# A change to a kernel

A Trainium2 kernel in raw Bass. Each change is traced through the code before it is run; then its result is given, and at the end why.

## The inputs

From the reference program:

~~~python
D_MODEL = 1024
BATCH = 1
SEQ = 256
DEPTH = 1
HEAD_DIM = 64
DIL_GROUPS = ((128, 1), (512, 4), (2048, 16))
DIL_HEADS = 4
DIL_WIDTH = len(DIL_GROUPS) * DIL_HEADS * HEAD_DIM
DIL_OUT = DIL_HEADS * HEAD_DIM
SWA_Q_HEADS = 16
SWA_KV_HEADS = 2
SWA_REP = SWA_Q_HEADS // SWA_KV_HEADS
SWA_WINDOW = 128
SWA_Q_WIDTH = SWA_Q_HEADS * HEAD_DIM
SWA_KV_WIDTH = SWA_KV_HEADS * HEAD_DIM
N_ALIBI_HEADS = SWA_Q_HEADS + len(DIL_GROUPS) * DIL_HEADS
ATTN_BLOCK = 128
SPLIT_SIZES = (DIL_WIDTH, DIL_WIDTH, DIL_WIDTH, SWA_Q_WIDTH, SWA_KV_WIDTH, SWA_KV_WIDTH, D_MODEL, D_MODEL)
SPLIT_POINTS = tuple(sum(SPLIT_SIZES[:i + 1]) for i in range(len(SPLIT_SIZES) - 1))
IN_COLS = sum(SPLIT_SIZES)
N_EXPERTS = 32
TOP_K = 4
D_FF = 1024
SWIGLU_LIMIT = 7.0
SWIGLU_ALPHA = 1.702
MOE_BLOCK = 128
LN_EPS = 1e-5
DEEPNORM_ALPHA = (2 * DEPTH) ** 0.25
DEEPNORM_BETA = (8 * DEPTH) ** -0.25
NEG_INF = -1e30
DEPTH_2 = 2
GRID_W = 64
CTX_LEN = 256
N_MIXERS = 2
CHUNK = 128
A_HEADS = 8
def setup_inputs(seed=0):
    out = dict(first_inputs(seed))
    for name, value in second_inputs(seed + 1).items():
        if name != "x":
            out[name + "_2"] = value
    return out
def setup_inputs(seed=0):
    import zlib
    import numpy as np
    out = dict(_drawn_inputs(seed))
    spreads = {}
    factors = {'sinks': 4.695,
     'b_gate': 6.561,
     'b_up': 8.0,
     'b_down': 4.538,
     'ctx_2': 4.363,
     'c_ctx_2': 5.753,
     'b_mod_2': 4.662,
     'a_norm_g_2': 27.799,
     'a_norm_b_2': 30.034,
     'a_b_s_2': 35.668,
     'b_w_gate_2': 4.322,
     'b_gate_bias_2': 8.0,
     'b_gn_g_2': 64.0}
    for name, (base, spread) in spreads.items():
        noise = np.random.default_rng([zlib.crc32(name.encode()), seed]).standard_normal(out[name].shape)
        drawn = base * np.exp(spread * noise) if base else spread * noise
        out[name] = __import__('jax').numpy.asarray(drawn.astype(out[name].dtype))
    for name, factor in factors.items():
        out[name] = (out[name] * factor).astype(out[name].dtype)
    return out
~~~

## The kernel

This version passes the check below. Parts that the changes do not touch are left out, as marked.

~~~python
from contextlib import ExitStack
import numpy as np
import concourse.bass as bass
from concourse import mybir
F32 = mybir.dt.float32
U32 = mybir.dt.uint32
I32 = mybir.dt.int32
ALU = mybir.AluOpType
ACT = mybir.ActivationFunctionType
AX = mybir.AxisListType
P = 128
D = 1024
KT = D // P
T = 256
TT = T // P
# ... lines 16 to 29 left out
ALPHA2 = 4.0 ** 0.25
SHIFT1, SCALE1, GATE1, SHIFT2, SCALE2, GATE2 = range(6)
PH, PK, NKEY = 8, 16, 128
GH, DK, DV, RANK, TAU = 4, 128, 256, 16, 16.0
# ... lines 34 to 36 left out
NSLOT = 6
# ... lines 38 to 48 left out
            def _(sp):
                for name in names:
                    sp.sem_clear(self.sems[name])
# ... lines 52 to 54 left out
    def up(self, ins, name, by=1):
# ... lines 56 to 58 left out
class Chain:
    def __init__(self, marks, eng, name):
        self.marks, self.eng, self.name = marks, eng, name
    def __call__(self, ins, name=None):
        name = name or self.name
        value = self.marks.up(ins, name)
        self.eng.wait_ge(self.marks(name), value)
# ... lines 66 to 68 left out
    def plan(self, names, banks):
        table = {}
        for i, name in enumerate(names):
            bank = banks[i % len(banks)]
            table[name] = (bank, self.used[bank])
            self.used[bank] += 1
        return table
    def wait_free(self, pe, where):
        bank, nth = where
        if nth:
            pe.wait_ge(self.marks(f"bank_free{bank}"), nth)
    def fill(self, ins, where):
        ins.then_inc(self.marks(f"bank_full{where[0]}"), 1)
    def wait_full(self, eng, where):
        eng.wait_ge(self.marks(f"bank_full{where[0]}"), where[1] + 1)
    def free(self, ins, where):
        ins.then_inc(self.marks(f"bank_free{where[0]}"), 1)
    def free_chained(self, eng, ins, where):
        ins.then_inc(self.marks(f"bank_free{where[0]}"), 1)
        eng.wait_ge(self.marks(f"bank_free{where[0]}"), where[1] + 1)
# ... lines 89 to 92 left out
        for n, (name, _, _) in enumerate(chunks):
# ... lines 94 to 104 left out
    def wait(self, pe, name, i=0):
        n = self.at[name] + i
        pe.wait_ge(self.marks(f"chunk_in{n % NSLOT}"), 16 * (n // NSLOT + 1))
        return self.mem[:, n % NSLOT, :].rearrange("p (k j) -> p k j", k=KT)
    def used(self, ins, name, i=0):
        ins.then_inc(self.marks(f"chunk_used{(self.at[name] + i) % NSLOT}"), 1)
def products(nc, out, pairs):
    for i, (lhs, rhs) in enumerate(pairs):
        last = nc.tensor.matmul(out, lhs, rhs, start=i == 0, stop=i == len(pairs) - 1)
    return last
# ... lines 115 to 118 left out
        self.ring = sb("ring", [P, NSLOT, SLOT])
        self.arena = sb("arena", [P, 16384])
        self.H = sb("H", [P, 4, D])
        self.X = sb("X", [P, 4, D])
# ... lines 123 to 130 left out
        self.count = sb("count", [1, 2], I32)
        self.norms, self.rows_sent = 0, 0
        self.ps = ctx.enter_context(nc.psum_tensor("ps", [P, 8, 512], F32))
    def const(self, name):
        a, n = CONST_AT[name]
        return self.consts[:, a:a + n]
    def part(self, start, *dims):
        size = int(np.prod(dims))
        flat = self.arena[:, start:start + size]
        names = "abcd"[:len(dims)]
        if len(dims) == 1:
            return flat
        return flat.rearrange(f"p ({' '.join(names)}) -> p {' '.join(names)}",
                              **{n: d for n, d in zip(names, dims)})
# ... lines 145 to 166 left out
    for block, (at, nk) in enumerate(((0, 128), (128, 256))):
# ... lines 168 to 170 left out
        for kind, s in enumerate(seen):
            out[:, kind, at:at + nk] = np.where(s, -d, FAR)
    return out
def attention(nc, d, m, M, banks, ring):
# ... lines 175 to 179 left out
    tmp = m.part(15360, 2, T)
    rows = m.H[:, :, :].rearrange("p a b -> p (a b)")
# ... lines 182 to 186 left out
    X = m.X
    ident = m.const("ident")
# ... lines 189 to 198 left out
    bias = m.part(15872, 512)
# ... lines 200 to 202 left out
    mods = banks.plan([("mod", i) for i in range(n_mod)], [7])
    gm = banks.plan([("m", i) for i in range(KT)], [0, 1, 2, 3])
    gx = banks.plan([("x", i) for i in range(4)], [4, 5, 6, 7])
    with nc.Block() as block:
        @block.gpsimd
        def _(pool):
            for i in range(n_mod):
                pool.wait_ge(M("mod_staged"), i + 1)
                for g in range(4):
                    col = (4 * (i % (n_mod // 2)) + g) * 512
                    pool.dma_start(d["mod"][i // (n_mod // 2), :, col:col + 512], stage[32 * g:32 * g + 2, i % 2, :])\
                        .then_inc(M(f"mod_out{i % 2}"), 16)
            for i in range(2):
                pool.wait_ge(M(f"mod_out{i}"), 64 * (n_mod // 2))
        @block.sync
        def _(sp):
            sp.dma_start(xT, d["xT"]).then_inc(M("xT_in"), 16)
            ring.load(sp, 2)
            sp.dma_start(m.consts[:, :], d["consts"]).then_inc(M("consts_in"), 16)
            sp.dma_start(dist, d["dist"]).then_inc(M("dist_in"), 16)
            sp.dma_start(sinks, d["sinks"].to_broadcast([P, 16])).then_inc(M("dist_in"), 16)
            sp.dma_start(c, d["c"]).then_inc(M("c_in"), 16)
            sp.dma_start(bias[0:4 * n_mod, :], d["b_mod"]).then_inc(M("c_in"), 16)
            sp.dma_start(X[:, 0:TT, :], d["x"].rearrange("(t p) c -> p t c", p=P)).then_inc(M("x_in"), 16)
            ring.load(sp, ring.upto("w_out", 2))
# ... lines 228 to 447 left out
        def _(dve):
# ... lines 449 to 508 left out
            for i in range(KT):
                where = gm["m", i]
                banks.wait_full(dve, where)
                ins = nc.vector.tensor_tensor(tmp, m.ps[:, where[0], :].rearrange("p (a b) -> p a b", a=2), both[:, :, i, :], ALU.mult)
# ... lines 513 to 516 left out
            for i in range(4):
                half, t = i // 2, i % 2
# ... lines 519 to 521 left out
                ins = nc.vector.scalar_tensor_tensor(out=part, in0=part, scalar=ALPHA1, in1=m.ps[:, where[0], :], op0=ALU.mult, op1=ALU.add)
# ... lines 523 to 527 left out
def norm_dve(nc, dve, step, m, M, x, n, out=None):
    out = x if out is None else out
    width = x.shape[-1]
    pieces = max(1, width // 512)
    for i in range(pieces):
        piece = x[:, i * 512:(i + 1) * 512] if pieces > 1 else x
        step(nc.vector.bn_stats(m.stats[:, 16 + 6 * i:22 + 6 * i], piece))
    step(nc.vector.bn_aggr(stat(m, "mv"), m.stats[:, 16:16 + 6 * pieces]))
    step(nc.vector.tensor_scalar(stat(m, "var"), m.stats[:, 29:30], EPS, None, ALU.add), "variance_ready")
    dve.wait_ge(M("std_ready"), n)
    step(nc.vector.reciprocal(stat(m, "rstd"), stat(m, "std")))
    step(nc.vector.tensor_scalar(out, x, m.stats[:, 28:29], stat(m, "rstd"), ALU.subtract, ALU.mult))
def norm_act(nc, act, m, M, n):
    act.wait_ge(M("variance_ready"), n)
# ... lines 542 to 551 stand in the diff
# ... lines 552 to 575 left out
        self.hT = m.part(2048, 4, 2, SLOTS)
# ... lines 577 to 580 left out
    n0 = m.norms
# ... lines 582 to 586 left out
        def _(sp):
            load_rows(sp, M, m, [d["lns"][i:i + 1, :] for i in range(4)])
            for dst, src in ((x.router, d["router_w"]), (x.router_b[0:1, :], d["router_b"]), (x.b_gate[0:NE, :], d["b_gate"]),
                             (x.b_up[0:NE, :], d["b_up"]), (x.b_down[0:NE, :], d["b_down"])):
                sp.dma_start(dst, src).then_inc(M("router_in"), 16)
            ring.load(sp, ring.at["moe"] + NSLOT)
            sp.dma_start(m.X[:, 2:4, :], d["ctx"].rearrange("(t p) c -> p t c", p=P)).then_inc(M("ctx_in"), 16)
            sp.wait_ge(M("ctx_in"), 16)
# ... lines 595 to 629 left out
        def _(act):
            for t in range(TT):
                norm_act(nc, act, m, M, n0 + t + 1)
            for i in range(4):
                t, half = i // 2, i % 2
                where = turn["t", i]
                banks.wait_full(act, where)
                ins = nc.scalar.activation(x.yT[:, 4 * half:4 * half + 4, t * P:(t + 1) * P],
                                           m.ps[:, where[0], :].rearrange("p (k c) -> p k c", k=4), ACT.Copy)
                banks.free_chained(act, ins, where)
                act.sem_inc(M("yT_ready"), 1)
            for t in range(TT):
                act.wait_ge(M("top_ready"), t + 1)
                nc.scalar.activation(x.exp[:, 0:TOPK], x.exp[:, 0:TOPK], ACT.Exp).then_inc(M("top_exp"), 1)
# ... lines 644 to 692 left out
def moe(nc, d, m, M, banks, ring):
# ... lines 694 to 698 left out
    n0 = m.norms
# ... lines 700 to 705 left out
    def at(p, e, base=0):
# ... lines 707 to 711 left out
    def picked(p, e, base=0):
        return e + base if p == 0 else (p - 1) * (NE + 1) + e + base
    def overflow(eng, body):
        count = eng.value_load(m.count[0:1, 0:1], min_val=0, max_val=T)
# ... lines 716 to 718 left out
    with nc.Block() as block:
# ... lines 720 to 796 left out
                        last = nc.tensor.transpose(m.ps[:, 6, j * P:(j + 1) * P], x.h[:, j * P:(j + 1) * P], m.const("ident"))
# ... lines 798 to 802 left out
                        last = nc.tensor.matmul(m.ps[:, 4, t * P:(t + 1) * P], x.weigh[:, t, :], m.const("ident"), start=True, stop=True)
# ... lines 804 to 841 left out
        def _(dve):
# ... lines 843 to 851 left out
                nc.vector.tensor_copy(x.select[0:NE, :], m.const("ident")[0:NE, bass.ds(e, 1)].to_broadcast([NE, SLOTS]))\
# ... lines 853 to 891 left out
            for t in range(TT):
                X = m.X[:, t, :]
# ... lines 894 to 898 left out
def mod_row(d, layer, stream, which):
    return d["mod"][layer, stream:stream + 1, which * D:(which + 1) * D]
def modulate(nc, d, m, M, banks, ring, layer, scale, shift, tiles):
    hT = m.part(0, KT, tiles * P)
    plan = banks.plan([(t, n) for t in range(tiles) for n in range(2)], list(range(8)))
    base = M.n.get("h_ready_now", 0)
    with nc.Block() as block:
        @block.sync
        def _(sp):
            load_rows(sp, M, m, [mod_row(d, layer, s, w) for s in range(tiles // 2) for w in (scale, shift)])
            if (layer, scale) == (1, SCALE1):
                ring.load(sp, ring.at["b_w_in"] + NSLOT)
        @block.vector
        def _(dve):
# ... lines 913 to 976 stand in the diff
    u = m.part(4096, tiles, D)
    v = m.part(8192, tiles, D)
    w_s = m.H[:, 0, :].rearrange("p (h c) -> p h c", h=8)
# ... lines 980 to 996 stand in the diff
            for n in range(4):
                w = ring.wait(pe, "a_w_in", n)
# ... lines 999 to 1003 left out
                pe.wait_ge(M(f"bank_full{where[0]}"), where[1] + 1)
                pe.sem_inc(M(f"chunk_used{(ring.at['a_w_in'] + n) % NSLOT}"), 1)
# ... lines 1006 to 1016 left out
            for t in range(tiles):
                pe.wait_ge(M("gated_ready"), t + 1)
                for n in range(2):
                    where = turned[t, n]
                    banks.wait_free(pe, where)
                    for k in range(4):
                        c = (4 * n + k) * P
# ... lines 1024 to 1038 stand in the diff
                where = z[n, t]
# ... lines 1040 to 1051 left out
            for t in range(tiles):
                for n in range(2):
                    where = turned[t, n]
                    banks.wait_full(act, where)
                    ins = nc.scalar.activation(hT[:, 4 * n:4 * n + 4, t * P:(t + 1) * P],
# ... lines 1057 to 1066 stand in the diff
                V = v[:, t, :]
                norm_dve(nc, dve, step, m, M, V, n0 + t + 1)
                step(nc.vector.tensor_tensor(V, V, row(m, 0), ALU.mult))
                step(nc.vector.tensor_tensor(V, V, row(m, 1), ALU.add), "v_normed")
            for t in range(tiles):
                dve.wait_ge(M("z_ready"), 3 * tiles + t + 1)
                for n in range(2):
                    where = mixed[t, n]
                    banks.wait_full(dve, where)
                    half = slice(n * 512, (n + 1) * 512)
                    bias = b_s[:, 4 * n:4 * n + 4].rearrange("p (h c) -> p h c", c=1).to_broadcast([P, 4, P])
                    ins = nc.vector.tensor_tensor(tmp[:, half].rearrange("p (h c) -> p h c", h=4),
# ... lines 1079 to 1094 stand in the diff
    groups = [(t, p, i) for t in range(tiles) for i in range(2) for p in range(2)]
    sc = banks.plan(groups, [4, 5, 6, 7])
    L = f"_{layer}"
    with nc.Block() as block:
        @block.sync
        def _(sp):
            sp.dma_start(keys, d["keys"][layer]).then_inc(M("keys_in"), 16)
            ring.load(sp, ring.at[f"w_q{layer}"] + 2 + NSLOT - FREE_SLOTS)
        @block.tensor
        def _(pe):
            for h in range(PH):
                if h % 4 == 0:
                    w = ring.wait(pe, f"w_q{layer}", h // 4)
# ... lines 1108 to 1127 left out
        def _(act):
            for h in range(PH):
                where = q["q", h]
                banks.wait_full(act, where)
                banks.free_chained(act, nc.scalar.activation(qT[:, h, :], m.ps[:, where[0], 0:tok], ACT.Copy), where)
                act.sem_inc(M("qT_ready" + L), 1)
            by_pair = out[:, 0:tiles * PAIRS * SCORES].rearrange("p (i a k) -> p i a k", a=2, k=SCORES // 2)
            for t, p, i in groups:
                where = sc[t, p, i]
                banks.wait_full(act, where)
                pair = t * PAIRS + 2 * i
                banks.free(nc.scalar.activation(by_pair[:, pair:pair + 2, p, :], m.ps[:, where[0], :].rearrange("p (i k) -> p i k", i=2),
                                                ACT.Copy), where)
        @block.vector
        def _(dve):
            at = tiles * PAIRS * SCORES
            dve.wait_ge(M("qT_ready" + L), PH)
            nc.vector.memset(out[:, at:at + SCORES], 0.0).then_inc(M("list_ended"), 1)
            dve.wait_ge(M("list_ended"), layer + 1)
class Search:
    def __init__(self, nc, dve, m, M, total):
        self.nc, self.dve, self.m, self.M, self.n, self.total = nc, dve, m, M, 0, total
        at = (4 * PAIRS + 1) * SCORES
        def part(size):
            nonlocal at
            at += size
            return pair_scores(m)[:, at - size:at]
# ... lines 1155 to 1159 left out
        self.sums = part(2 * PK * PK)
# ... lines 1161 to 1169 left out
        for ins in instructions:
# ... lines 1171 to 1173 left out
    def stage(self, n, scores_at, exp_count):
        v = self.nc.vector
        s, rest, best, best_at, top, top_at = self.s, self.rest, self.best, self.best_at, self.top, self.top_at
        sums = self.sums.rearrange("p (h k) -> p h k", h=2)
# ... lines 1178 to 1211 left out
        elif n in (14, 15):
            half, rows_ = n - 14, 2 * PK
# ... lines 1214 to 1221 left out
        elif n == 16:
            z3 = self.z.rearrange("p (a h o) -> p a h o", a=2, o=1)
            self.each([v.tensor_copy(self.z[:, 0:2], top[:, :, 0])])
            v.tensor_tensor(top, top, z3[:, 0, :, :].to_broadcast([P, 2, PK]), ALU.subtract).then_inc(self.M("peer_top"), 1)
# ... lines 1226 to 1233 left out
        elif n == 19:
            self.each([v.scalar_tensor_tensor(out=self.m.idx, in0=self.found[:, 0, :], scalar=float(NKEY), in1=self.found[:, 1, :],
                                              op0=ALU.mult, op1=ALU.add)])
# ... lines 1237 to 1243 stand in the diff
    sums = banks.plan([(t, n) for t in range(tiles) for n in range(2)], list(range(2 * tiles)))
# ... lines 1245 to 1250 stand in the diff
                with pool.Fori(0, pairs) as i:
                    for hh in range(2):
                        done = i * 2 * PK + ((first + t) * slots + hh * PK)
                        pool.wait_ge(M("idx_ready"), i * 2 + ((first + t) * PH + layer + hh + 1))
                        for lot in range(PK // LOT):
                            for table, bufs, free, arrived in ((d[f"u{layer}"], u_buf, "u_free", "u_in"),
                                                               (d[f"v{layer}"], v_buf, "v_free", "v_in")):
                                for j in range(LOT):
                                    k = lot * LOT + j
                                    b = k % BUFS
                                    pool.wait_ge(M(free), done + k + 1)
# ... lines 1262 to 1265 left out
        def _(dve):
# ... lines 1267 to 1272 left out
            for n in range(SEARCH_END + 1):
                head.stage(n, slice(0, SCORES), searched + 1)
# ... lines 1275 to 1281 stand in the diff
                    def stage(n):
                        following.stage(n, bass.ds(i * SCORES + (t * PAIRS + 1) * SCORES, SCORES), i + (done + 1))
                    for hh in range(2):
                        for k in range(PK):
                            b = k % BUFS
                            dve.wait_ge(M(f"u_in{b}"), arrivals(t, i, hh, k))
                            nc.vector.scalar_tensor_tensor(out=u_buf[b], in0=u_buf[b], scalar=1.0, in1=m.H[:, t, :], op0=ALU.mult,
                                                           op1=ALU.mult, accum_out=m.dots[:, k:k + 1]).then_inc(M("u_free"), 1)
# ... lines 1290 to 1299 left out
                            if k == LOT - 1:
                                dve.wait_ge(M("v_free"), i * 2 * PK + ((first + t) * slots + hh * PK + BUFS))
                                nc.vector.tensor_copy(cur[1 - hh], m.idx[:, (1 - hh) * PK:(2 - hh) * PK]).then_inc(M("idx_ready"), 1)
# ... lines 1303 to 1308 stand in the diff
            top = Search(nc, None, m, M, None).top
            def search_exp(count):
                act.wait_ge(M("peer_top"), count)
# ... lines 1312 to 1317 stand in the diff
                            search_exp(i + (searched + t * PAIRS + 2))
                        for k in range(PK):
                            n = (first + t) * slots + hh * PK + k
                            if k % LOT == 0:
                                act.wait_ge(M("u_free"), i * 2 * PK + (n + LOT + BUFS))
                                a = slice(k, k + LOT)
                                nc.scalar.activation(m.act[:, a], m.dots[:, a], ACT.Gelu_apprx_tanh).then_inc(M("gelu_done"), 1)
# ... lines 1325 to 1330 stand in the diff
                pe.sem_inc(M("v_free"), BUFS)
            for t in range(tiles):
                out = [m.ps[:, sums[t, n][0], :] for n in range(2)]
                for n in range(2):
                    banks.wait_free(pe, sums[t, n])
# ... lines 1336 to 1346 left out
                            last.then_inc(M("v_free"), 1)
# ... lines 1348 to 1354 stand in the diff
    k_end = m.part(0, tiles, 2, GH * DK)
    v = m.part(4096, tiles, D)
# ... lines 1357 to 1360 left out
    yT = m.part(0, KT, T)
    H = m.H[:, :, :].rearrange("p a b -> p (a b)")
    qT = H[:, 0:1024].rearrange("p (h t) -> p h t", h=GH)
    kT = H[:, 1024:2048].rearrange("p (h t) -> p h t", h=GH)
    glT = H[:, 2048:3072].rearrange("p (j t) -> p j t", j=2)
# ... lines 1366 to 1368 left out
    w_gate = X2[:, 256:1280].rearrange("p (j n) -> p j n", j=2)
    E = m.ring[:, 4:6, :].rearrange("p a b -> p (a b)")
    q_in = E[:, 0:2048].rearrange("p (j h t) -> p j h t", j=2, h=GH)
    k_in = E[:, 2048:4096].rearrange("p (j h t) -> p j h t", j=2, h=GH)
    S = E[:, 4096:5120].rearrange("p (j b e) -> p j b e", j=2, b=2)
    att = E[:, 5120:6144].rearrange("p (b c) -> p b c", b=2)
    decay = E[:, 6144:6208]
    ab = E[:, 6208:7232].rearrange("p (b c) -> p b c", b=2)
# ... lines 1377 to 1388 stand in the diff
    outs = banks.plan([("o", h) for h in range(GH)], [0, 1])
# ... lines 1390 to 1392 left out
    for h in range(GH):
        for s in range(7):
            for j in range(2):
# ... lines 1396 to 1401 stand in the diff
            sp.dma_start(w_gl, d["b_w_gl"]).then_inc(M("gla_in"), 16)
# ... lines 1403 to 1408 stand in the diff
            for j in range(2):
                where = proj["gl", j]
                banks.wait_free(pe, where)
# ... lines 1412 to 1417 stand in the diff
                if kind in ("kT", "qT"):
                    for half in range(2):
# ... lines 1420 to 1425 left out
                if n + 1 == len(jobs) or jobs[n + 1][1] != chunk:
                    pe.wait_ge(M(f"bank_full{where[0]}"), where[1] + 1)
# ... lines 1428 to 1440 stand in the diff
                    where = cums["b", j, i]
# ... lines 1442 to 1452 left out
                    banks.fill(nc.tensor.matmul(m.ps[:, where[0], :], m.const(("after", "before")[j]), g[:, t, j, :], start=True, stop=True), where)
# ... lines 1454 to 1462 left out
            def scores(h):
                where = atts["att", h]
                banks.wait_free(pe, where)
                for j in range(2):
                    for t in range(TT):
                        cols = slice(t * P, (t + 1) * P)
# ... lines 1469 to 1503 left out
            for t in range(TT):
                pe.wait_ge(M("y_gla"), t + 1)
                for n in range(2):
                    where = turned[t, n]
                    banks.wait_free(pe, where)
                    for c in range(4):
                        at = (4 * n + c) * P
# ... lines 1511 to 1525 stand in the diff
            for j in range(2):
                where = proj["gl", j]
# ... lines 1528 to 1535 stand in the diff
                func, scale = ACT.Copy, 1.0
                if kind == "k":
# ... lines 1538 to 1542 left out
                else:
                    dst = (kT if kind == "kT" else qT)[:, 2 * i:2 * i + 2, :].rearrange("p a b -> p (a b)")
# ... lines 1545 to 1556 stand in the diff
# ... lines 1557 to 1583 left out
            for t in range(TT):
                for n in range(2):
                    where = turned[t, n]
                    banks.wait_full(act, where)
                    ins = nc.scalar.activation(yT[:, 4 * n:4 * n + 4, t * P:(t + 1) * P],
# ... lines 1589 to 1611 stand in the diff
                    step(nc.vector.tensor_tensor(dst[:, j, 2 * i:2 * i + 2, :].rearrange("p a b -> p (a b)"),
                                                 src[:, 2 * i:2 * i + 2, :].rearrange("p a b -> p (a b)"), ab[:, sign, :], ALU.mult), "in_ready")
# ... lines 1614 to 1617 left out
            def masked(h):
# ... lines 1619 to 1624 left out
                for j in range(2):
                    part = a[:, j * T:(j + 1) * T].rearrange("p (t i) -> p t i", t=TT)
                    mask = m.const(("fwd", "bwd")[j]).rearrange("p (o i) -> p o i", o=1).to_broadcast([P, TT, P])
                    ins = nc.vector.tensor_tensor(part, part, mask, ALU.mult)
# ... lines 1629 to 1633 left out
            for h in range(GH):
                if h + 1 < GH:
                    masked(h + 1)
                for s in range(7):
                    for j in range(2):
# ... lines 1639 to 1648 left out
                        else:
                            col = (j * GH + h) * 8 + 2 * t + c
                            ins = nc.vector.scalar_tensor_tensor(out=new, in0=S[:, j, (s - 1) % 2, :], scalar=decay[:, col:col + 1], in1=kv_,
# ... lines 1652 to 1659 left out
                banks.free_chained(dve, nc.vector.memset(m.stats[:, 40:41], 0.0), where)
            dve.wait_ge(M("gla_in"), 48)
# ... lines 1662 to 1668 stand in the diff
        m = Memory(nc, ctx)
        d = dict(d, mod=nc.dram_tensor("mod_rows", [2, 2, 6 * D], F32, kind="Internal").ap())
        M = Marks(nc, ctx)
        banks = Banks(M)
# ... lines 1673 to 1684 left out
        ring = Ring(M, m.ring, chunks)
        attention(nc, d, m, M, banks, ring)
        route(nc,d,m,M,banks,ring)
# ... lines 1688 to 1706 stand in the diff
# ... lines 1707 to 1772 left out
~~~

## The check

Each version is built for the chip and then run in the instruction-level simulator with its race detector on. The run must end, and the outputs must be finite and agree with the reference within bounds. A version can fail by a data race, a semaphore race, a deadlock, NaN or inf, wrong values, a read of memory that it has not written, or a refusal by the build. The simulator fills memory that was never written with NaN and refuses most reads of bytes that still belong to an earlier tile.

## Change 1, to the kernel above

~~~diff
--- before.py
+++ after.py
@@ -542,10 +542,13 @@
     nc.scalar.activation(stat(m, "std"), stat(m, "var"), ACT.Sqrt).then_inc(M("std_ready"), 1)
 def row(m, i):
     return m.part(12288, 4, D)[:, i, :]
-def load_rows(sp, M, m, sources):
+def load_rows(sp, M, m, sources, places=None):
     for i, src in enumerate(sources):
-        sp.dma_start(row(m, i), src.to_broadcast([P, D])).then_inc(M("rows_in"), 16)
+        sp.dma_start(places[i] if places else row(m, i), src.to_broadcast([P, D])).then_inc(M("rows_in"), 16)
     m.rows_sent += 16 * len(sources)
+def residual_rows(d, layer, which, gate, streams):
+    n = 2 * layer + which
+    return [mod_row(d, layer, s, gate) for s in range(streams)] + [d["ln_g"][n:n + 1, :], d["ln_b"][n:n + 1, :]]
 class Experts:
     def __init__(self, m):
         self.yT = m.part(0, KT, T)
@@ -913,64 +916,46 @@
             step = Chain(M, dve, "dve_step")
             dve.wait_ge(M("rows_in"), m.rows_sent)
             for t in range(tiles):
-                step(nc.vector.tensor_tensor(m.H[:, t, :], m.X[:, t, :], row(m, 2 * (t // 2)), ALU.mult))
-                step(nc.vector.tensor_tensor(m.H[:, t, :], m.H[:, t, :], row(m, 2 * (t // 2) + 1), ALU.add), "h_ready_now")
+                modulate_tile(nc, step, m, t, row(m, 2 * (t // 2)), row(m, 2 * (t // 2) + 1))
         @block.tensor
         def _(pe):
             for t in range(tiles):
-                pe.wait_ge(M("h_ready_now"), base + t + 1)
-                for n in range(2):
-                    where = plan[t, n]
-                    banks.wait_free(pe, where)
-                    for k in range(4):
-                        last = nc.tensor.transpose(m.ps[:, where[0], k * P:(k + 1) * P],
-                                                   m.H[:, t, (4 * n + k) * P:(4 * n + k + 1) * P], m.const("ident"))
-                    banks.fill(last, where)
+                turn_h(nc, pe, m, M, banks, plan, t, base + t + 1)
         @block.scalar
         def _(act):
             for t in range(tiles):
-                for n in range(2):
-                    where = plan[t, n]
-                    banks.wait_full(act, where)
-                    ins = nc.scalar.activation(hT[:, 4 * n:4 * n + 4, t * P:(t + 1) * P],
-                                               m.ps[:, where[0], :].rearrange("p (k c) -> p k c", k=4), ACT.Copy)
-                    banks.free(ins, where)
-def residual(nc, d, m, M, banks, sums, layer, gate, which, tiles, out=None):
-    n0 = m.norms
-    m.norms += tiles
-    tmp = m.part(4096, D)
-    base = M.n.get("x_done", 0)
-    with nc.Block() as block:
-        @block.sync
-        def _(sp):
-            load_rows(sp, M, m, [mod_row(d, layer, 0, gate), mod_row(d, layer, tiles // 2 - 1, gate),
-                                 d["ln_g"][2 * layer + which:2 * layer + which + 1, :], d["ln_b"][2 * layer + which:2 * layer + which + 1, :]])
-            if out is not None:
-                view = out.rearrange("a (t p) c -> p (a t) c", p=P)
-                for t in range(tiles):
-                    sp.wait_ge(M("x_done"), base + t + 1)
-                    sp.dma_start(view[:, t, :], m.X[:, t, :]).then_inc(M("stored"), 16)
-                sp.wait_ge(M("stored"), 16 * tiles)
-        @block.scalar
-        def _(act):
-            for t in range(tiles):
-                norm_act(nc, act, m, M, n0 + t + 1)
-        @block.vector
-        def _(dve):
-            step = Chain(M, dve, "dve_step")
-            dve.wait_ge(M("rows_in"), m.rows_sent)
-            for t in range(tiles):
-                X = m.X[:, t, :]
-                for n in range(2):
-                    where = sums[t, n]
-                    banks.wait_full(dve, where)
-                    half = slice(n * 512, (n + 1) * 512)
-                    ins = nc.vector.tensor_tensor(tmp[:, half], m.ps[:, where[0], :], row(m, t // 2)[:, half], ALU.mult)
-                    banks.free_chained(dve, ins, where)
-                step(nc.vector.scalar_tensor_tensor(out=X, in0=X, scalar=ALPHA2, in1=tmp, op0=ALU.mult, op1=ALU.add))
-                norm_dve(nc, dve, step, m, M, X, n0 + t + 1)
-                step(nc.vector.tensor_tensor(X, X, row(m, 2), ALU.mult))
-                step(nc.vector.tensor_tensor(X, X, row(m, 3), ALU.add), "x_done")
+                hT_out(nc, act, m, banks, plan, hT, t)
+def residual_tile(nc, dve, step, m, M, banks, sums, t, n, gate, g, b):
+    X, tmp = m.X[:, t, :], m.H[:, t, :]
+    banks.wait_full(dve, sums[t, 0])
+    banks.wait_full(dve, sums[t, 1])
+    for half in range(2):
+        where = sums[t, half]
+        cols = slice(half * 512, (half + 1) * 512)
+        ins = nc.vector.tensor_tensor(tmp[:, cols], m.ps[:, where[0], :], gate[:, cols], ALU.mult)
+        banks.free_chained(dve, ins, where)
+    step(nc.vector.scalar_tensor_tensor(out=X, in0=X, scalar=ALPHA2, in1=tmp, op0=ALU.mult, op1=ALU.add))
+    norm_dve(nc, dve, step, m, M, X, n)
+    step(nc.vector.tensor_tensor(X, X, g, ALU.mult))
+    step(nc.vector.tensor_tensor(X, X, b, ALU.add), "x_done")
+def modulate_tile(nc, step, m, t, scale, shift):
+    step(nc.vector.tensor_tensor(m.H[:, t, :], m.X[:, t, :], scale, ALU.mult))
+    step(nc.vector.tensor_tensor(m.H[:, t, :], m.H[:, t, :], shift, ALU.add), "h_ready_now")
+def turn_h(nc, pe, m, M, banks, plan, t, count):
+    pe.wait_ge(M("h_ready_now"), count)
+    for n in range(2):
+        where = plan[t, n]
+        banks.wait_free(pe, where)
+        for k in range(4):
+            last = nc.tensor.transpose(m.ps[:, where[0], k * P:(k + 1) * P],
+                                       m.H[:, t, (4 * n + k) * P:(4 * n + k + 1) * P], m.const("ident"))
+        banks.fill(last, where)
+def hT_out(nc, act, m, banks, plan, hT, t):
+    for n in range(2):
+        where = plan[t, n]
+        banks.wait_full(act, where)
+        banks.free(nc.scalar.activation(hT[:, 4 * n:4 * n + 4, t * P:(t + 1) * P],
+                                        m.ps[:, where[0], :].rearrange("p (k c) -> p k c", k=4), ACT.Copy), where)
 def chunk_mlp(nc, d, m, M, banks, ring):
     tiles = 4
     hT = m.part(0, KT, tiles * P)
@@ -980,17 +965,26 @@
     b_s = m.H[:, 1, 0:8]
     tmp = m.H[:, 2, :]
     n0 = m.norms
-    m.norms += tiles
+    m.norms += 2 * tiles
+    ends = [m.part(8192 + i * D, D) for i in range(4)]
+    mods = [m.part(12288 + i * D, D) for i in range(4)]
+    new_hT = m.part(4096, KT, tiles * P)
+    norm_rows = m.rows_sent + 32
+    base = M.n.get("h_ready_now", 0)
     z = banks.plan([(n, t) for n in range(4) for t in range(tiles)], list(range(8)))
     mixed = banks.plan([(t, n) for t in range(tiles) for n in range(2)], list(range(8)))
     turned = banks.plan([(t, n) for t in range(tiles) for n in range(2)], list(range(8)))
     sums = banks.plan([(t, n) for t in range(tiles) for n in range(2)], list(range(8)))
+    back = banks.plan([(t, n) for t in range(tiles) for n in range(2)], list(range(8)))
     with nc.Block() as block:
         @block.sync
         def _(sp):
             sp.dma_start(w_s, d["a_w_s"]).then_inc(M("mlp_in"), 16)
             sp.dma_start(b_s, d["a_b_s"]).then_inc(M("mlp_in"), 16)
             load_rows(sp, M, m, [d["a_norm"][i:i + 1, :] for i in range(2)])
+            sp.wait_ge(M("gated_ready"), tiles)
+            load_rows(sp, M, m, residual_rows(d, 0, 0, GATE1, 2), ends)
+            load_rows(sp, M, m, [mod_row(d, 0, s, w) for s in range(2) for w in (SCALE2, SHIFT2)], mods)
             ring.load(sp, ring.at["w_q0"] + 2 + NSLOT - FREE_SLOTS)
         @block.tensor
         def _(pe):
@@ -1024,15 +1018,20 @@
                         last = nc.tensor.transpose(m.ps[:, where[0], k * P:(k + 1) * P], u[:, t, c:c + P], m.const("ident"))
                     banks.fill(last, where)
             pe.wait_ge(M("gatedT_ready"), 2 * tiles)
-            for n in range(2):
-                w = ring.wait(pe, "a_w_out", n)
-                for t in range(tiles):
+            w = [ring.wait(pe, "a_w_out", n) for n in range(2)]
+            for t in range(tiles):
+                for n in range(2):
                     where = sums[t, n]
                     banks.wait_free(pe, where)
-                    last = products(nc, m.ps[:, where[0], :], [(hT[:, k, t * P:(t + 1) * P], w[:, k, :]) for k in range(KT)])
+                    last = products(nc, m.ps[:, where[0], :], [(hT[:, k, t * P:(t + 1) * P], w[n][:, k, :]) for k in range(KT)])
                     banks.fill(last, where)
-                pe.wait_ge(M(f"bank_full{where[0]}"), where[1] + 1)
+                if t >= 2:
+                    turn_h(nc, pe, m, M, banks, back, t - 2, base + t - 1)
+            for n in range(2):
+                pe.wait_ge(M(f"bank_full{sums[tiles - 1, n][0]}"), sums[tiles - 1, n][1] + 1)
                 pe.sem_inc(M(f"chunk_used{(ring.at['a_w_out'] + n) % NSLOT}"), 1)
+            for t in range(tiles - 2, tiles):
+                turn_h(nc, pe, m, M, banks, back, t, base + t + 1)
         @block.scalar
         def _(act):
             def gelu(n, t):
@@ -1057,10 +1056,16 @@
                                                m.ps[:, where[0], :].rearrange("p (k c) -> p k c", k=4), ACT.Copy)
                     banks.free_chained(act, ins, where)
                     act.sem_inc(M("gatedT_ready"), 1)
+            for t in range(tiles):
+                norm_act(nc, act, m, M, n0 + tiles + t + 1)
+                if t >= 2:
+                    hT_out(nc, act, m, banks, back, new_hT, t - 2)
+            for t in range(tiles - 2, tiles):
+                hT_out(nc, act, m, banks, back, new_hT, t)
         @block.vector
         def _(dve):
             step = Chain(M, dve, "dve_step")
-            dve.wait_ge(M("rows_in"), m.rows_sent)
+            dve.wait_ge(M("rows_in"), norm_rows)
             dve.wait_ge(M("mlp_in"), 32)
             for t in range(tiles):
                 dve.wait_ge(M("z_ready"), tiles + t + 1)
@@ -1079,16 +1084,21 @@
                                                   m.ps[:, where[0], :].rearrange("p (h c) -> p h c", h=4), bias, ALU.add)
                     banks.free_chained(dve, ins, where)
                 step(nc.vector.tensor_tensor(u[:, t, :], u[:, t, :], tmp, ALU.mult), "gated_ready")
-    return sums
+            dve.wait_ge(M("rows_in"), m.rows_sent)
+            for t in range(tiles):
+                residual_tile(nc, dve, step, m, M, banks, sums, t, n0 + tiles + t + 1, ends[t // 2], ends[2], ends[3])
+                modulate_tile(nc, step, m, t, mods[2 * (t // 2)], mods[2 * (t // 2) + 1])
 PAIRS = PH // 2
 SCORES = 4 * NKEY
-FREE_SLOTS = 3
+FREE_SLOTS = 4
+def peer_rows(m):
+    return [m.ring[:, NSLOT - FREE_SLOTS, i * D:(i + 1) * D] for i in range(4)]
 def pair_scores(m):
-    return m.ring[:, NSLOT - FREE_SLOTS:, :].rearrange("p a b -> p (a b)")
+    return m.ring[:, NSLOT - FREE_SLOTS + 1:, :].rearrange("p a b -> p (a b)")
 def scores(nc, d, m, M, banks, ring, layer, tiles):
     tok = tiles * P
-    hT = m.part(0, KT, tok)
-    qT = m.part(4096, PH, tok)
+    hT = m.part(4096, KT, tok)
+    qT = m.part(0, PH, tok)
     keys = m.part(8192, NKEY)
     out = pair_scores(m)
     q = banks.plan([("q", h) for h in range(PH)], [0, 1, 2, 3])
@@ -1237,7 +1247,12 @@
 SEARCH_END = 19
 SEARCH_STEPS = 1 + 4 * 5 + 2 + 2 * 5 + 4 + 6 + 1 + 2 + 1 + 1
 BUFS, LOT = 8, 4
-def peer(nc, d, m, M, banks, layer, tiles, first):
+def peer(nc, d, m, M, banks, layer, tiles, first, out_dram=None):
+    n0 = m.norms
+    m.norms += tiles
+    streams = tiles // 2
+    rows = peer_rows(m)
+    x_base = M.n.get("x_done", 0)
     u_buf = [m.part(b * D, D) for b in range(BUFS)]
     v_buf = [m.part((BUFS + b) * D, D) for b in range(BUFS)]
     cur = [m.cur_idx[:, 0:PK], m.cur_idx[:, PK:2 * PK]]
@@ -1245,6 +1260,15 @@
     pairs = PH // 2
     slots = PH * PK
     with nc.Block() as block:
+        @block.sync
+        def _(sp):
+            load_rows(sp, M, m, residual_rows(d, layer, 1, GATE2, streams), rows)
+            if out_dram is not None:
+                view = out_dram.rearrange("a (t p) c -> p (a t) c", p=P)
+                for t in range(tiles):
+                    sp.wait_ge(M("x_done"), x_base + t + 1)
+                    sp.dma_start(view[:, t, :], m.X[:, t, :]).then_inc(M("stored"), 16)
+                sp.wait_ge(M("stored"), 16 * tiles)
         @block.gpsimd
         def _(pool):
             for t in range(tiles):
@@ -1275,7 +1299,13 @@
             nc.vector.tensor_copy(m.wts[:, 0:2 * PK], m.wts[:, 2 * PK:4 * PK]).then_inc(M("wts_moved"), 1)
             nc.vector.tensor_copy(cur[0], m.idx[:, 0:PK]).then_inc(M("idx_ready"), 1)
             dve.wait_ge(M("wts_moved"), searched + 1)
+            dve.wait_ge(M("rows_in"), m.rows_sent)
+            step = Chain(M, dve, "dve_step")
+            def finish(t):
+                residual_tile(nc, dve, step, m, M, banks, sums, t, n0 + t + 1, rows[t // 2], rows[streams], rows[streams + 1])
             for t in range(tiles):
+                if t:
+                    finish(t - 1)
                 with dve.Fori(0, pairs) as i:
                     done = searched + t * PAIRS + 1
                     following = Search(nc, dve, m, M, lambda n: i * SEARCH_STEPS + (done * SEARCH_STEPS + n))
@@ -1303,6 +1333,7 @@
                     dve.wait_ge(M("act_ready"), i * (2 * PK // LOT) + ((first + t + 1) * slots // LOT - (pairs - 1) * 2 * PK // LOT))
                     nc.vector.tensor_copy(m.wts[:, 0:2 * PK], m.wts[:, 2 * PK:4 * PK]).then_inc(M("wts_moved"), 1)
                     dve.wait_ge(M("wts_moved"), i + (done + 1))
+            finish(tiles - 1)
         @block.scalar
         def _(act):
             searched = first * PAIRS + layer
@@ -1312,6 +1343,8 @@
                 nc.scalar.activation(top, top, ACT.Exp).then_inc(M("peer_exp"), 1)
             search_exp(searched + 1)
             for t in range(tiles):
+                if t:
+                    norm_act(nc, act, m, M, n0 + t)
                 with act.Fori(0, pairs) as i:
                     for hh in range(2):
                         if hh == 1:
@@ -1325,6 +1358,7 @@
                                 act.wait_ge(M("act_ready"), i * (2 * PK // LOT) + (n // LOT + 1))
                             act.wait_ge(M("v_free"), i * 2 * PK + (n - 3 + BUFS))
                             nc.scalar.activation(m.diag[k % 4], m.const("ident"), ACT.Copy, scale=m.act[:, k:k + 1]).then_inc(M("diag_ready"), 1)
+            norm_act(nc, act, m, M, n0 + tiles)
         @block.tensor
         def _(pe):
             if first == 0:
@@ -1348,7 +1382,6 @@
                 for n in range(2):
                     last = nc.tensor.matmul(out[n], m.const("zero"), m.H[:, t, 0:512], start=False, stop=True, skip_group_check=True)
                     banks.fill(last, sums[t, n])
-    return sums
 def gla(nc, d, m, M, banks, ring):
     tiles = 4
     hT = m.part(0, KT, tiles * P)
@@ -1377,12 +1410,17 @@
     low = X2[:, 1280:1792]
     assert [(ring.at["b_w_in"] + n) % NSLOT for n in (4, 5)] == [4, 5]
     n0 = m.norms
-    m.norms += TT * GH
+    m.norms += TT * GH + TT
+    new_hT = m.part(4096, KT, T)
+    ends = [m.part(8192 + i * D, D) for i in range(4)] + [m.part(2048, D)]
+    base = M.n.get("h_ready_now", 0)
     jobs = [("k", 0, t) for t in range(tiles)] + [("kT", 0, i) for i in range(2)]
     jobs += [("v", 1 + n, t) for n in range(2) for t in range(tiles)] + [("qT", 3, i) for i in range(2)]
     jobs += [("r", 4 + n, t) for n in range(2) for t in range(TT)]
     proj = banks.plan([("gl", j) for j in range(2)] + jobs, [0, 1, 2, 3])
-    zs = banks.plan([("z", t, j) for t in range(tiles) for j in range(2)], [4, 5])
+    gate_jobs = [(t, j) for t in range(tiles) for j in range(2)]
+    zs = banks.plan([("z", t, j) for t, j in gate_jobs], [4, 5])
+    early_ab = m.part(15360, 2, 512)
     cums = banks.plan([("b", j, i) for j in range(2) for i in range(2)], [6, 7])
     sufs = banks.plan([("e", t, j) for t in range(tiles) for j in range(2)] + ["decay"], [6, 7])
     atts = banks.plan([("att", h) for h in range(GH)], [2, 3])
@@ -1396,6 +1434,7 @@
                 kv[h, s, j] = banks.plan(["x"], [4 + 2 * j + steps[j][s][1]])["x"]
     turned = banks.plan([(t, n) for t in range(TT) for n in range(2)], [4, 5, 6, 7])
     sums = banks.plan([(t, n) for t in range(TT) for n in range(2)], [0, 1, 2, 3])
+    back = banks.plan([(t, n) for t in range(TT) for n in range(2)], [4, 5, 6, 7])
     with nc.Block() as block:
         @block.sync
         def _(sp):
@@ -1403,6 +1442,8 @@
             sp.dma_start(w_gate[0:RANK + 1, :, :], d["b_w_gate"]).then_inc(M("gla_in"), 16)
             sp.dma_start(gn, d["b_gn_g"].to_broadcast([P, D])).then_inc(M("gla_in"), 16)
             ring.load(sp, ring.at["b_w_out"] + 2 + NSLOT)
+            sp.wait_ge(M("y_gla"), 1)
+            load_rows(sp, M, m, residual_rows(d, 1, 0, GATE1, 1) + [mod_row(d, 1, 0, w) for w in (SCALE2, SHIFT2)], ends)
         @block.tensor
         def _(pe):
             pe.wait_ge(M("gla_in"), 48)
@@ -1412,6 +1453,14 @@
                 banks.fill(products(nc, m.ps[0:RANK, where[0], :], [(w_gl[:, c, j * RANK:(j + 1) * RANK], hT[:, c, :]) for c in range(KT)]), where)
             for n, job in enumerate(jobs):
                 kind, chunk, i = job
+                if n % 2 == 0 and n // 2 < len(gate_jobs):
+                    if n == 0:
+                        pe.wait_ge(M("glT_ready"), 2)
+                    t, j = gate_jobs[n // 2]
+                    where = zs["z", t, j]
+                    banks.wait_free(pe, where)
+                    banks.fill(nc.tensor.matmul(m.ps[:, where[0], :], glT[0:RANK + 1, j, t * P:(t + 1) * P], w_gate[0:RANK + 1, j, :],
+                                                start=True, stop=True), where)
                 w = ring.wait(pe, "b_w_in", chunk)
                 where = proj[job]
                 banks.wait_free(pe, where)
@@ -1428,13 +1477,6 @@
                     pe.sem_inc(M(f"chunk_used{(ring.at['b_w_in'] + chunk) % NSLOT}"), 1)
                     if n + 1 == len(jobs):
                         pe.sem_inc(M("projected"), 1)
-            pe.wait_ge(M("glT_ready"), 2)
-            for t in range(tiles):
-                for j in range(2):
-                    where = zs["z", t, j]
-                    banks.wait_free(pe, where)
-                    banks.fill(nc.tensor.matmul(m.ps[:, where[0], :], glT[0:RANK + 1, j, t * P:(t + 1) * P], w_gate[0:RANK + 1, j, :],
-                                                start=True, stop=True), where)
             pe.wait_ge(M("g_ready_gla"), tiles * 2)
             for j in range(2):
                 for i in range(2):
@@ -1511,15 +1553,18 @@
                         last = nc.tensor.transpose(m.ps[:, where[0], c * P:(c + 1) * P], o[:, t, at:at + P], m.const("ident"))
                     banks.fill(last, where)
             pe.wait_ge(M("yT_gla"), 2 * TT)
-            for n in range(2):
-                w = ring.wait(pe, "b_w_out", n)
-                for t in range(TT):
+            w = [ring.wait(pe, "b_w_out", n) for n in range(2)]
+            for t in range(TT):
+                for n in range(2):
                     where = sums[t, n]
                     banks.wait_free(pe, where)
-                    last = products(nc, m.ps[:, where[0], :], [(yT[:, c, t * P:(t + 1) * P], w[:, c, :]) for c in range(KT)])
+                    last = products(nc, m.ps[:, where[0], :], [(yT[:, c, t * P:(t + 1) * P], w[n][:, c, :]) for c in range(KT)])
                     banks.fill(last, where)
-                pe.wait_ge(M(f"bank_full{where[0]}"), where[1] + 1)
+            for n in range(2):
+                pe.wait_ge(M(f"bank_full{sums[TT - 1, n][0]}"), sums[TT - 1, n][1] + 1)
                 pe.sem_inc(M(f"chunk_used{(ring.at['b_w_out'] + n) % NSLOT}"), 1)
+            for t in range(TT):
+                turn_h(nc, pe, m, M, banks, back, t, base + t + 1)
         @block.scalar
         def _(act):
             act.wait_ge(M("glT_ones"), 1)
@@ -1528,8 +1573,16 @@
                 banks.wait_full(act, where)
                 banks.free_chained(act, nc.scalar.activation(glT[0:RANK, j, :], m.ps[0:RANK, where[0], :], ACT.Copy), where)
                 act.sem_inc(M("glT_ready"), 1)
-            for job in jobs:
+            for n, job in enumerate(jobs):
                 kind, chunk, i = job
+                if n % 2 == 0 and n // 2 < len(gate_jobs):
+                    act.wait_ge(M("abs_ready"), n // 2 + 1)
+                    a = early_ab[:, n // 2 % 2, :]
+                    nc.scalar.activation(a, a, ACT.Exp, scale=-1.0).then_inc(M("act_step"), 1)
+                    act.wait_ge(M("act_step"), n // 2 + 1)
+                    nc.scalar.activation(a, a, ACT.Ln, bias=1.0).then_inc(M("log_ready"), 1)
+                if kind == "r":
+                    act.wait_ge(M("g_ready_gla"), len(gate_jobs))
                 where = proj[job]
                 banks.wait_full(act, where)
                 src = m.ps[:, where[0], :]
@@ -1545,12 +1598,7 @@
                     scale = 1.0 if kind == "kT" else DK ** -0.5
                 banks.free_chained(act, nc.scalar.activation(dst, src, func, scale=scale), where)
                 act.sem_inc(M("gla_proj"), 1)
-            for n in range(tiles * 2):
-                act.wait_ge(M("abs_ready"), n + 1)
-                a = ab[:, n % 2, :]
-                nc.scalar.activation(a, a, ACT.Exp, scale=-1.0).then_inc(M("act_step"), 1)
-                act.wait_ge(M("act_step"), n + 1)
-                nc.scalar.activation(a, a, ACT.Ln, bias=1.0).then_inc(M("log_ready"), 1)
+            act.wait_ge(M("projected"), 1)
             for n, (j, i) in enumerate([(j, i) for j in range(2) for i in range(2)]):
                 where = cums["b", j, i]
                 banks.wait_full(act, where)
@@ -1589,23 +1637,27 @@
                                                m.ps[:, where[0], :].rearrange("p (c q) -> p c q", c=4), ACT.Copy)
                     banks.free_chained(act, ins, where)
                     act.sem_inc(M("yT_gla"), 1)
+            for t in range(TT):
+                norm_act(nc, act, m, M, n0 + TT * GH + t + 1)
+            for t in range(TT):
+                hT_out(nc, act, m, banks, back, new_hT, t)
         @block.vector
         def _(dve):
             step = Chain(M, dve, "dve_step")
             step(nc.vector.memset(glT[0:RANK + 1, :, :], 1.0), "glT_ones")
-            dve.wait_ge(M("projected"), 1)
             for n, (t, j) in enumerate([(t, j) for t in range(tiles) for j in range(2)]):
                 where = zs["z", t, j]
                 banks.wait_full(dve, where)
                 z = m.ps[:, where[0], :]
                 step(nc.vector.tensor_copy(low, z))
-                a = ab[:, n % 2, :]
+                a = early_ab[:, n % 2, :]
                 ins = nc.vector.scalar_tensor_tensor(out=a, in0=z, scalar=-1.0, in1=low, op0=ALU.mult, op1=ALU.max)
                 banks.free_chained(dve, ins, where)
                 dve.sem_inc(M("abs_ready"), 1)
                 dve.wait_ge(M("log_ready"), n + 1)
                 step(nc.vector.scalar_tensor_tensor(out=g[:, t, j, :], in0=low, scalar=0.0, in1=a, op0=ALU.min, op1=ALU.subtract), "g_ready_gla")
             dve.wait_ge(M("gla_proj"), len(jobs))
+            dve.wait_ge(M("projected"), 1)
             for n, (j, i) in enumerate([(j, i) for j in range(2) for i in range(2)]):
                 for sign, (dst, src) in enumerate(((q_in, qT), (k_in, kT))):
                     dve.wait_ge(M("exp_ready_gla"), 2 * n + sign + 1)
@@ -1662,7 +1714,10 @@
             for t in range(TT):
                 step(nc.vector.tensor_tensor(o[:, t, :], o[:, t, :], gn, ALU.mult))
                 step(nc.vector.tensor_tensor(o[:, t, :], o[:, t, :], r[:, t, :], ALU.mult), "y_gla")
-    return sums
+            dve.wait_ge(M("rows_in"), m.rows_sent)
+            for t in range(TT):
+                residual_tile(nc, dve, step, m, M, banks, sums, t, n0 + TT * GH + t + 1, ends[0], ends[1], ends[2])
+                modulate_tile(nc, step, m, t, ends[3], ends[4])
 LASTING = ("bank_", "chunk_", "dve_step", "rows_in", "variance_ready", "std_ready", "consts_in")
 def program(nc, d, out):
     with ExitStack() as ctx:
@@ -1688,19 +1743,13 @@
         moe(nc,d,m,M,banks,ring)
         M.retire(LASTING)
         modulate(nc, d, m, M, banks, ring, 0, SCALE1, SHIFT1, 4)
-        sums = chunk_mlp(nc, d, m, M, banks, ring)
-        residual(nc, d, m, M, banks, sums, 0, GATE1, 0, 4)
-        modulate(nc, d, m, M, banks, ring, 0, SCALE2, SHIFT2, 4)
+        chunk_mlp(nc, d, m, M, banks, ring)
         scores(nc, d, m, M, banks, ring, 0, 4)
-        sums = peer(nc, d, m, M, banks, 0, 4, 0)
-        residual(nc, d, m, M, banks, sums, 0, GATE2, 1, 4)
+        peer(nc, d, m, M, banks, 0, 4, 0)
         modulate(nc, d, m, M, banks, ring, 1, SCALE1, SHIFT1, 4)
-        sums = gla(nc, d, m, M, banks, ring)
-        residual(nc, d, m, M, banks, sums, 1, GATE1, 0, 2)
-        modulate(nc, d, m, M, banks, ring, 1, SCALE2, SHIFT2, 2)
+        gla(nc, d, m, M, banks, ring)
         scores(nc, d, m, M, banks, ring, 1, 2)
-        sums = peer(nc, d, m, M, banks, 1, 2, 4)
-        residual(nc, d, m, M, banks, sums, 1, GATE2, 1, 2, out)
+        peer(nc, d, m, M, banks, 1, 2, 4, out)
 def chunked(w):
     lead = w.shape[:-2]
     n = w.shape[-1] // 512
~~~

### Trace

1. Hunks in order.
- `load_rows` gains `places`; `residual_rows` is new.
- `modulate` is split into `modulate_tile`, `turn_h`, `hT_out`. `residual` becomes `residual_tile`, whose scratch is `m.H[:, t, :]`.
- `chunk_mlp`: `ends` at arena 8192, `mods` at 12288, `new_hT` at 4096, plan `back`, a gated row load, products ordered tile first.
- `FREE_SLOTS` 3 to 4; `peer_rows` in ring slot 2; `pair_scores` starts one slot later relative to `FREE_SLOTS`.
- `scores`: `hT` at 4096, `qT` at 0.
- `peer`: rows, a sync body, `finish`, extra `norm_act`.
- `gla`: gate work interleaved with projections, `early_ab` at 15360, rows in `ends`, residual and modulation at the end.
- `program`: separate residual and second modulate calls go.

2. Row counts in `chunk_mlp`. `norm_rows = m.rows_sent + 32` is taken before the two `a_norm` rows are sent, so it names exactly those. Could a later row DMA satisfy it instead? The later eight wait for `gated_ready` >= 4, which DVE produces only after passing `norm_rows`. The final wait reads `m.rows_sent` after the sync body is traced, so it includes all ten new rows. Closed.

3. Memory under those rows. `ends` is 8192..12287, exactly `v`. The mixing matmuls read `v`; DVE takes each `mixed` bank after `bank_full`, then makes `gated_ready`. Four of those cover all reads of `v`. `mods` covers old rows 0 and 1, read by DVE before that. `new_hT` is 4096..8191, exactly `u`. ACT writes it only after `banks.wait_full` on all eight `turned` banks, thus after the last transpose of `u`. H0 (`w_s`), H1 (`b_s`) and H2 (`tmp`) are dead when DVE has finished mixing and the bias. Closed.

4. Is there a cycle in the tail of `chunk_mlp`? PE: sums for t=0, 1, 2, then turn 0 (`base+1`), sums 3, turn 1 (`base+2`), then turns 2 and 3 (`base+3`, `base+4`). DVE: residual and modulate 0 need sums 0 and ACT's norm 0. ACT: norms 0, 1, 2, `hT_out` 0, norm 3, `hT_out` 1, then 2 and 3. Norm 2 needs sums 2, issued before turn 0. Norm 3 needs sums 3, issued after turn 0, which needs only DVE tile 0. Bank 0 carries `sums[0,0]` then `back[0,0]`; the latter waits for DVE's free. Every wait points backward.
Norm numbers are `n0+5..n0+8` on both engines, and `m.norms` grows by 8. Chunk release waits for banks 6 and 7 of `sums[3,n]`; the Trainium skill's tensor engine page says MATMULs complete in program order, so all earlier reads of those weights are finished.

5. Ring slots. The assert puts `b_w_in` at slot 0. Hence `w_q0` has slots 4, 5 and `a_w_out` 2, 3, with `a_w_in` in 4, 5, 0, 1, if the list follows that order. The limit `w_q0+2+6-4` is `w_q0+4`: `b_w_in` chunks 0 and 1 enter slots 0 and 1, nothing enters slot 2. The later modulate loads up to `b_w_in+6`, after `peer` ended. `pair_scores` begins at 6-4+1=3, as before. `peer_rows` fills slot 2 with four times 1024 = 4096 columns. In layer 1 slot 2 held `w_q1` chunk 0, used in `scores`. Closed.
One question: `ring.load` in `chunk_mlp` now sits behind `gated_ready`. If part of `a_w_in` were still unloaded, PE would wait on it for ever. The six chunks of `a_w_in` and `a_w_out` fit the ring together, but the load in `moe` is left out. It remains an open risk.

6. `scores`: `new_hT` at 4096 with width 512 (layer 0) or 256 (layer 1) matches `hT = m.part(4096, KT, tok)`. `qT` spans 0..4095 at most, and keys start at 8192. No overlap.

7. `peer`. Rows: two streams give gate0, gate1, g, b, read as `rows[0..1]`, `rows[2]`, `rows[3]`; one stream gives gate, g, b as `rows[0]`, `[1]`, `[2]`. Does overwriting `m.H[:, t, :]` meet a reader? PE's closing matmuls read `m.H[:, t, 0:512]` for both halves; `residual_tile` waits for both banks before the first write. DVE's own dot products on H[t] are behind the same fill, through `u_free`, gelu, `diag_ready` and PE. The opening PE lines are left out; if they read H, the printed closing form uses the tile's own index.

8. Can `finish(t-1)` stall tile t-1? DVE has already issued its last `idx_ready` and waited for the last `act_ready` before leaving the loop, so POOL, ACT and PE can complete. ACT runs `norm_act(n0+t)` after its loop for tile t-1, then enters tile t. For four tiles: norms `n0+1..n0+3` between loops and `n0+4` after, matching DVE. The chain steps are outside `Fori`, so static counts hold. The output stores wait for `x_base+t+1`; `x_base` is 4+4+2=10 for layer 1 and each tile adds one. Closed.

9. `gla` gate interleave. There are 4+2+8+2+4=20 jobs; gates run at n=0,2..14, eight in all. At n=0 PE waits for `glT_ready` 2, made by ACT before its job loop. PE fills z bank 4, DVE makes `abs_ready` 1, ACT makes `log_ready` 1, DVE makes `g_ready_gla` 1, and ACT drains job 0. At n=8, gate 4 reuses bank 4 after DVE freed gate 2. At n=14, gate 7 is issued before job 14. ACT reaches r jobs 16..19 and waits for eight g values, all available. No engine waits for a later PE item. `early_ab` alternates by parity, with DVE waiting for `log_ready` and reading before the next write.

10. What shares 15360..16383? Declarations of `g`, `r`, `o` are left out. The wait `if kind == "r": act.wait_ge(M("g_ready_gla"), len(gate_jobs))` guards an r buffer there. Ring slots 4 and 5 (`ab`, `q_in`) are not touched as scratch before `projected`: both ACT and DVE wait for it before the cumulative phase. `low` is 1280..1791 of X2, beyond `w_gate` 256..1279, so the earlier write does not harm it.

11. `gla` tail. `yT` occupies 0..2047, `ends[4]` 2048..3071 in dead `k_end`, `new_hT` 4096..6143 in dead `v`. `ends[0..3]` at 8192..12287 load after `y_gla` 1; all heads are done by then. If `o` or the second `r` tile lay there it would be overwritten, but the lines that place them are missing; g, of 4096 columns, fits that span, and its matmuls have been consumed. Scratch H0 and H1 cover `qT` and `kT`, read by DVE long before. Sums use banks 0..3 and `back` 4..7; PE finishes sums before turning. Norms 9 and 10 after eight head norms match.

12. Dropped loads: five rows in `gla` are gate, g, b, scale, shift and are read as `ends[0..4]` in that order. `mods` is scale and shift per stream, read at `2*(t//2)`. No value changes.

13. Nothing printed fails. The riskiest new access is the write of residual products into `m.H[:, t, :]` in `peer`, closed by the two `banks.wait_full` lines at the head of `residual_tile`. What remains are unseen placements in `gla` and the preload of `a_w_in`. The forecast is a pass.

Verdict before the run: it passes the check (chance of passing: 82 in 100).

### Result

The version passed the check.

## Why change 1 passed

A near version failed with a data race:

~~~text
RaceCondition: Single-core race (core 0)
WRITE(sb_H) without proper synchronization with prior op READ(sb_H) which is PE instruction #4153, but this WRITE is only synchronized with PE instructions through #4152.
Prior Instruction I-8750 :  PE Matmult out=[dt.float32@ps_set+512:[[4096, 128], [1, 512]]] in=[dt.float32@sb_H_set:[[4096, 128], [1, 512]], dt.float32@sb_consts_set+1026:[[1154, 128], [1, 128]]] start_tensor_calc=False stop_tensor_calc=True tile_size=(128, 128) tile_position=(0, 0)  update:S[bank_full1]++1
[cut]
~~~

From that version to this one:

~~~diff
--- before.py
+++ after.py
@@ -928,7 +928,8 @@
 def residual_tile(nc, dve, step, m, M, banks, sums, t, n, gate, g, b):
     X, tmp = m.X[:, t, :], m.H[:, t, :]
+    banks.wait_full(dve, sums[t, 0])
+    banks.wait_full(dve, sums[t, 1])
     for half in range(2):
         where = sums[t, half]
-        banks.wait_full(dve, where)
         cols = slice(half * 512, (half + 1) * 512)
         ins = nc.vector.tensor_tensor(tmp[:, cols], m.ps[:, where[0], :], gate[:, cols], ALU.mult)
~~~

The easiest place to break is the new scratch in `residual_tile`: `tmp = m.H[:, t, :]`, where the old `residual` used `m.part(4096, D)`. In `peer`, PE ends tile t with two matmuls, one per n. Both read `m.H[:, t, 0:512]` and each fills its own bank. The first full bank says nothing about the second matmul's read.

The near version waited for each bank inside the `half` loop. After `sums[t, 0]` DVE wrote H while the second matmul could still be reading it. The message shows this: the prior read is PE instruction #4153, but the write is ordered only through #4152. The reader writes `ps_set+512`, updates `bank_full1` and has `start_tensor_calc=False stop_tensor_calc=True`. That fits the closing matmul of tile 0 with n=1, since `sums[0, 1]` is bank 1. The message prints only `WRITE(sb_H)`; that it is the half 0 `tensor_tensor` is likely.

The passing version puts `banks.wait_full(dve, sums[t, 0])` and `banks.wait_full(dve, sums[t, 1])` before any write, so both reads are finished. The rule, from the message and the code, is that a write must be ordered after every earlier read of the same bytes, even a read for another bank. In `chunk_mlp` and `gla` the `sums` products read `hT` or `yT`, so this hazard belongs to `peer`.

The trace in hindsight. The forecast was right. Step 7 decided it: it names both closing matmuls' reads of `m.H[:, t, 0:512]` and notes that both banks are awaited "before the first write". Step 13 ranks that access as the riskiest, and the near version's race confirms it.



Steps 5, 7, 10 and 11 rested partly on left-out lines: the load in `moe`, PE's opening lines in `peer`, and the places of `g`, `r` and `o` in `gla`. The pass settles these for the simulator: no wait hung on an unloaded chunk, and no overlap showed up as a race or a wrong value. It settles nothing about the chip.

To carry over. When scratch moves into a buffer that another engine's matmuls read, list every matmul that reads it, including zero matmuls that only close an accumulation, and check that the first write waits for the last of them and not just for the bank it is about to drain.
